# A change to a kernel

A Trainium2 kernel in raw Bass. Each change is traced through the code before it is run; then its result is given, and at the end why.

## The inputs

From the reference program:

~~~python
D_MODEL = 1024
BATCH = 1
SEQ = 512
DEPTH = 1
MIX_WIDTH = D_MODEL
ATTN_WIDTH = D_MODEL // 2
GDN_WIDTH = MIX_WIDTH - ATTN_WIDTH
DIFF_HEAD_DIM = 128
DIFF_QK_DIM = DIFF_HEAD_DIM // 2
DIFF_HEADS = ATTN_WIDTH // DIFF_HEAD_DIM
ATTN_BLOCK = 128
GDN_HEAD_DIM = 128
GDN_HEADS = GDN_WIDTH // GDN_HEAD_DIM
CONV_WIDTH = 4
GDN_CHUNK = 64
IN_COLS = 3 * ATTN_WIDTH + 4 * GDN_WIDTH + 2 * GDN_HEADS
N_KEYS = 128
N_EXPERTS = N_KEYS * N_KEYS
PEER_HEADS = 8
PEER_TOPK = 16
PEER_KEY_DIM = 256
PEER_HALF = PEER_KEY_DIM // 2
PEER_BLOCK = 128
MOD_CHUNKS = 6
NORM_EPS = 1e-6
NEG_INF = -1e30
kernel_name = "hymba_diffattn_gdn_peer_layer"
_drawn_inputs = setup_inputs
def setup_inputs(seed: int = 0) -> dict:
    key = jax.random.key(seed)
    ks = jax.random.split(key, 24)
    D = D_MODEL
    def nrm(k, shape, scale):
        return jax.random.normal(k, shape, jnp.float32) * scale
    dt = jnp.exp(jax.random.uniform(ks[10], (DEPTH, GDN_HEADS), jnp.float32,
                                    minval=math.log(1e-3), maxval=math.log(1e-1)))
    return {
        "x": nrm(ks[0], (BATCH, SEQ, D), 1.0),
        "c": nrm(ks[1], (BATCH, D), 1.0),
        "w_mod": nrm(ks[2], (DEPTH, D, MOD_CHUNKS * D), 0.5 * D ** -0.5),
        "b_mod": nrm(ks[3], (DEPTH, MOD_CHUNKS * D), 0.01),
        "pre_mix_gain": 1.0 + nrm(ks[4], (DEPTH, D), 0.02),
        "post_mix_gain": 1.0 + nrm(ks[5], (DEPTH, D), 0.02),
        "pre_ffn_gain": 1.0 + nrm(ks[6], (DEPTH, D), 0.02),
        "post_ffn_gain": 1.0 + nrm(ks[7], (DEPTH, D), 0.02),
        "w_in": nrm(ks[8], (DEPTH, D, IN_COLS), D ** -0.5),
        "conv_w": nrm(ks[9], (DEPTH, CONV_WIDTH, 3 * GDN_WIDTH), CONV_WIDTH ** -0.5),
        "a_log": jnp.log(jax.random.uniform(ks[11], (DEPTH, GDN_HEADS), jnp.float32,
                                             minval=1.0, maxval=16.0)),
        "dt_bias": dt + jnp.log(-jnp.expm1(-dt)),
        "lambda_q1": nrm(ks[12], (DEPTH, DIFF_QK_DIM), 0.1),
        "lambda_k1": nrm(ks[13], (DEPTH, DIFF_QK_DIM), 0.1),
        "lambda_q2": nrm(ks[14], (DEPTH, DIFF_QK_DIM), 0.1),
        "lambda_k2": nrm(ks[15], (DEPTH, DIFF_QK_DIM), 0.1),
        "attn_norm_gain": 1.0 + nrm(ks[16], (DEPTH, DIFF_HEAD_DIM), 0.02),
        "gdn_norm_gain": 1.0 + nrm(ks[17], (DEPTH, GDN_HEAD_DIM), 0.02),
        "w_out": nrm(ks[18], (DEPTH, MIX_WIDTH, D), MIX_WIDTH ** -0.5),
        "w_query": nrm(ks[19], (DEPTH, D, PEER_HEADS * PEER_KEY_DIM), D ** -0.5),
        "sub_keys": nrm(ks[20], (DEPTH, PEER_HEADS, 2, N_KEYS, PEER_HALF), PEER_HALF ** -0.5),
        "expert_down": nrm(ks[21], (DEPTH, N_EXPERTS, D), D ** -0.5),
        "expert_up": nrm(ks[22], (DEPTH, N_EXPERTS, D), D ** -0.5),
    }
def setup_inputs(seed=0):
    import zlib
    import numpy as np
    out = dict(_drawn_inputs(seed))
    spreads = {}
    factors = {'post_ffn_gain': 8.0, 'lambda_q2': 4.591, 'gdn_norm_gain': 3.018}
    for name, (base, spread) in spreads.items():
        noise = np.random.default_rng([zlib.crc32(name.encode()), seed]).standard_normal(out[name].shape)
        drawn = base * np.exp(spread * noise) if base else spread * noise
        out[name] = __import__('jax').numpy.asarray(drawn.astype(out[name].dtype))
    for name, factor in factors.items():
        out[name] = (out[name] * factor).astype(out[name].dtype)
    return out
~~~

## The kernel

This version passes the check below. Parts that the changes do not touch are left out, as marked.

~~~python
import math
from contextlib import ExitStack
import concourse.bass as bass
from concourse import mybir
F32 = mybir.dt.float32
F32R = mybir.dt.float32r
BF16 = mybir.dt.bfloat16
I32 = mybir.dt.int32
U32 = mybir.dt.uint32
ALU = mybir.AluOpType
ACT = mybir.ActivationFunctionType
AX_X = mybir.AxisListType.X
# ... lines 13 to 16 left out
NB = SEQ // P
# ... lines 18 to 31 left out
T_VA, T_Z, T_KQ, T_GDN, T_OUT, T_QUERY = 0, 4, 8, 16, 28, 36
# ... lines 33 to 58 left out
GDN_ORDER = (4, 5, 6, 7, 0, 1, 2, 3, 8, 9, 10, 11)
# ... lines 60 to 64 left out
def build(nc, x, c, mod_tiles, mod_bias_col, gain_cols, in_tiles,
# ... lines 66 to 71 left out
    with ExitStack() as ctx:
        def sem(name):
            return ctx.enter_context(nc.semaphore(name))
# ... lines 75 to 88 left out
        small = at("small", [P, 64], F32)
# ... lines 90 to 146 left out
        whi_x = at("whi_x", [P, 2, D // 2], F32R, k_at - 4 * SEQ * 4)
        wlo_x = at("wlo_x", [P, 2, D // 2], F32R)
        whi_y = at("whi_y", [P, 2, D // 2], F32R, k_at + 4 * SEQ * 4)
        wlo_y = at("wlo_y", [P, 2, D // 2], F32R)
        LT = at("LT", [P, NB, 512], F32, acts)
        LM = at("LM", [P, NB, 512], F32)
        QKT = at("QKT", [P, NB, 512], F32)
        wT = at("wT", [P, NB, 512], F32)
        egT = at("egT", [P, NB, 512], F32, cursor[0] - NB * 512 * 4)
        carried = vbeta[:, 0, :]
        E = vbeta
        v_copy = {10: state, 11: vnew}
        def out_weights(n):
            if n % 4 >= 2:
                return ((whi_x, wlo_x), (whi_y, wlo_y))[n % 4 - 2]
            return (whi[:, n % SPLIT, :].rearrange("p (a n) -> p a n", a=2),
                    wlo[:, n % SPLIT, :].rearrange("p (a n) -> p a n", a=2))
        def o_hi(k):
            return act_hi[:, k, :] if k < 4 else act_lo[:, k - 4, :]
        def o_lo(k):
            return act_hi[:, k + 4, :] if k < 4 else act_lo[:, k, :]
        M_NOT_AFTER, M_NOT_U, M_U, M_FIRST, MT = 0, 1, 2, 3, 4
        def mask4(m):
            return masks[:, m, :].unsqueeze(1).to_broadcast([P, H, P])
        def by_head(ap):
            return ap.rearrange("p (h n) -> p h n", h=H)
        conv_w = mrow[:, 0:48].rearrange("p (n j) -> p n j", n=12)
        hgain = mrow[:, 48:50]
        lam_in = mrow[:, 304:560]
        lam = mrow[:, 560:564]
        eps_t = small[:, 0:1]
        ssq = small[:, 4:8]
        rstd = small[:, 8:12]
# ... lines 180 to 189 stand in the diff
        CEXP_STEPS = (2, 3, 5, 6)
        SUMS_AT = 10
        ROW_BANK = (3, 4, 5, 2)
        GRAM_BANK = (6, 0, 3, 4)
        T1_BANK = (5, 2, 3, 4)
        def g16(i):
            return gsm[:, 16 * i:16 * i + 16]
        g_last = gsm[:, 144:160]
        sums = gsm[:, 216:264]
        cum, cum_last, k_sums, q_sums = (gsm[:, 216 + 16 * i:232 + 16 * i] for i in range(4))
        o_ms = gsm[:, 176:208]
        def heads(g0):
            return o_ms.rearrange("p (b g) -> p b g", b=NB)[:, :, g0:g0 + 4]
        alog4 = gsm[:, 208:212]
        dt4 = gsm[:, 212:216]
        bank = [ctx.enter_context(nc.psum_tensor(f"bank{i}", [P, 512], F32)) for i in range(8)]
        cursor[0] = phase
        S = at("S", [P, NB, 2 * PH, P], F32)
        keys = at("keys", [P, 2 * PH, P], F32)
        qTs = at("qTs", [P, 2, SEQ], F32)
        hfl2 = at("hfl2", [P, 4, SEQ], F32)
        modf = at("modf", [P, 8, D], F32, phase + 32 * 1024)
        zeros = at("zeros", [P, NB * SEQ], F32, kq)
        cursor[0] = phase + 64 * 1024
        whi4 = at("whi4", [P, WSLOT, D], F32R)
        wlo4 = at("wlo4", [P, WSLOT, D], F32R)
        late = cursor[0]
        aout = at("aout", [P, 2, SEQ], F32)
        cand = at("cand", [P, PH, 256], F32)
        match = at("match", [P, PH, TOPK, TOPK], BF16)
        topf = at("topf", [P, 2 * PH, TOPK], BF16)
        best = at("best", [P, PH, TOPK], F32)
        pos = at("pos", [P, P], U32)
# ... lines 223 to 253 left out
        tokcol = small[:, 60:64]
# ... lines 255 to 257 left out
        s_used = sem("split_used")
# ... lines 259 to 284 left out
        s_kq = sem("attn_kq_copied")
        s_nat = sem("natural_tiles_copied")
        s_ba = sem("ba_done")
        s_gcol = sem("gate_columns")
        s_gsp = sem("gate_rows")
        s_gate = sem("gate_rows_copied")
        s_bas = sem("ba_weights_split")
        s_baT = sem("ba_columns")
        s_bac = sem("ba_columns_copied")
        s_sq = sem("qk_squares")
        s_l2 = sem("q_norm_sums")
        s_l2r = sem("qk_norm_logs")
        s_ce = sem("q_decays_exp")
        s_vc = sem("last_v_tiles_copied")
        s_lam = sem("lambda_sums_then_gdn_rows")
        s_lame = sem("lambda_exp_then_gdn_rows_exp")
        s_sc = sem("attn_scores")
        s_mx = sem("attn_max")
        s_ex = sem("attn_exp")
        s_pd = sem("attn_diff")
        s_pt = sem("attn_transposed")
        s_ptc = sem("attn_transposed_copied")
        s_av = sem("attn_values")
        s_oa = sem("attn_out_copied")
        s_gcol2 = sem("gdn_log_columns")
        s_row = sem("gdn_decay_rows")
        s_du = [sem("gdn_decay_args"), sem("gdn_decay_args_transposed")]
        s_de = sem("gdn_decay_exp")
        s_kg = sem("gdn_grams")
        s_tc = sem("inv_T_transpose_copied")
        s_tm = sem("inv_T_updated")
        s_tr = sem("inv_T_transposed")
        s_t0 = sem("inv_first_T")
# ... lines 318 to 323 stand in the diff
        s_td = sem("inv_T_ready")
        s_uw = sem("gdn_uw")
        s_uwc = sem("gdn_uw_copied")
        s_t1 = sem("inv_first_T_transposed")
        s_qg = sem("q_decayed")
        s_car = sem("scan_state_decayed")
        s_osq = sem("gdn_head_squares")
        s_asq = sem("attn_head_squares_then_roots")
        s_ams = sem("attn_mean_squares_then_inverse_roots")
        s_ona = sem("attn_heads_normed")
        s_wS = sem("scan_wS")
        s_vn = sem("scan_vnew")
        s_kv = sem("scan_kv")
        s_qkv = sem("scan_outputs")
        s_st = sem("scan_state")
        s_oc = sem("scan_out_copied")
        s_oms = sem("head_mean_squares")
        s_omr = sem("head_roots")
        s_on = sem("heads_normed")
        s_oT = sem("o_transposed")
        s_ohi = sem("o_hi")
        s_olo = sem("o_lo")
        s_xr = sem("x_again_landed")
        s_rx = sem("x1_inverse_root")
        s_yg = sem("y_gated")
        s_x1 = [sem(f"x1_ready{b}") for b in range(NB)]
        s_x1o = sem("x1_stored")
        s_key = sem("keys_landed")
        s_qT = sem("query_copied")
        s_qs = sem("key_scores")
        s_S = sem("key_scores_copied")
        s_act = sem("gelu_done")
        s_ast = [sem(f"act_stored{i}") for i in range(2)]
# ... lines 357 to 393 left out
        def _(sp):
# ... lines 395 to 422 left out
            for n in range(T_KQ, T_OUT):
                for m in range(4 * n - 16, min(4 * n - 12, 40)):
                    load_mod(m)
                load_raw(n, in_tiles[n if n < T_GDN else T_GDN + GDN_ORDER[n - T_GDN]])
            for n in range(4):
                load_raw(T_OUT + n, out_tiles[n])
# ... lines 429 to 432 left out
            for n in range(4, 8):
                load_raw(T_OUT + n, out_tiles[n])
# ... lines 435 to 449 left out
            def down_tiles(t0, count):
                with sp.Fori(0, count // 4) as i:
                    for j in range(4):
                        t = i * 4 + (t0 + j)
# ... lines 454 to 474 left out
                sp.wait_ge(s_ast[r], 16 * (N_TILES // 2))
            def up_tile(t, j, raw_more, gates_more):
                slot = (T_UP + AHEAD + j) % RAW
                if raw_more:
                    sp.wait_ge(s_lo, t + (T_UP + AHEAD - RAW + 1))
                    dq(raw[:, slot, :], expert_tiles[t + (N_TILES + AHEAD)]).then_inc(s_raw[slot], 16)
                if gates_more:
                    sp.wait_ge(s_cf, t + RAW)
                    gates_in(t + 2 * RAW - 1, (j + RAW - 1) % RAW)
            for r in range(RAW - 1):
                sp.wait_ge(s_cf, r + 1)
                gates_in(r + RAW, r)
            with sp.Fori(0, N_TILES // 4 - 2) as i:
                for j in range(4):
                    up_tile(i * 4 + j, j, True, True)
            for b in range(NB):
                dq(x1[:, b, :], x1_dram[b]).then_inc(s_x1l, 16)
            for t in range(N_TILES - 8, N_TILES):
                up_tile(t, t % 4, t + AHEAD < N_TILES, t + 2 * RAW - 1 < N_TILES)
            for b in FINISH:
                for half in range(2):
                    if b == FINISH[-1] or half == 0:
                        sp.wait_ge(s_yo[b], half + 1)
                    if b == FINISH[-1]:
                        w = slice(half * 512, (half + 1) * 512)
                        dq(out[b][:, w], yo[:, b, w]).then_inc(s_out, 16)
                    elif half == 0:
                        dq(out[b], yo[:, b, :]).then_inc(s_out, 16)
            sp.wait_ge(s_out, 16 * (NB + 1))
        @block.gpsimd
        def _(pool):
            g = nc.gpsimd
# ... lines 507 to 512 stand in the diff
                   allow_small_or_imprecise_dtypes=True)
            g.iota(iota16[:], pattern=[[1, TOPK]], base=0, channel_multiplier=0,
                   allow_small_or_imprecise_dtypes=True)
            g.iota(iotaN[:], pattern=[[1, P]], base=0, channel_multiplier=0,
                   allow_small_or_imprecise_dtypes=True)
            g.iota(tokcol, pattern=[[P, NB]], base=0, channel_multiplier=1,
                   allow_small_or_imprecise_dtypes=True)
            g.drain()
            g.affine_select(out=ident[:], in_=ident[:], compare_op=ALU.not_equal, fill=1.0, base=0,
                            pattern=[[-1, P]], channel_multiplier=1).then_inc(s_pool, 1)
            def lo(n, j):
                pool.wait_ge(s_hi, n + 1)
                g.tensor_tensor(wlo[:, j % SPLIT, :], raw[:, j % RAW, :],
                                whi[:, j % SPLIT, :].bitcast(F32), ALU.subtract).then_inc(s_lo, 1)
            def lows(t0, t1):
                with pool.Fori(0, (t1 - t0) // RAW) as i:
                    for j in range(RAW):
                        lo(i * RAW + (t0 + j), t0 + j)
            def by_head(ap):
                return ap.rearrange("p (h n) -> p h n", h=H)
            pool.wait_ge(s_lo, T_KQ)
# ... lines 534 to 539 stand in the diff
                q = qkvT[:, 0:H, t * P:(t + 1) * P]
                last = g.tensor_tensor(q, q, by_head(egT[:, t, :]), ALU.mult)
            last.then_inc(s_qg, 1)
            for n in range(T_OUT, T_OUT + 2):
                lo(n, n)
            pool.wait_ge(s_uw, NB)
            for c in range(NCH - 1):
                pool.wait_ge(s_st, c + 1)
                g.tensor_tensor(by_head(carried), by_head(state[:]),
                                g_last[:, 4 * c:4 * c + 4].unsqueeze(2).to_broadcast([P, H, P]),
                                ALU.mult).then_inc(s_car, 1)
            for n in range(T_OUT + 2, T_QUERY):
                pool.wait_ge(s_hi, n + 1)
                h, l = out_weights(n)
                g.tensor_tensor(l[:], raw[:, n % RAW, :].rearrange("p (a n) -> p a n", a=2),
                                h[:].bitcast(F32), ALU.subtract).then_inc(s_lo, 1)
            lows(T_QUERY, T_DOWN)
            for n in range(T_DOWN, T_DOWN + POOL_DOWN):
                pool.wait_ge(s_hi, n + 1)
                g.tensor_tensor(wlo4[:, n % WSLOT, :], raw[:, n % RAW, :],
                                whi4[:, n % WSLOT, :].bitcast(F32), ALU.subtract).then_inc(s_lo, 1)
            act_cells = act_dram.rearrange("n p s -> (n p s)").unsqueeze(1)
            expert_rows = expert_tiles.rearrange("n p d -> (n p) d")
            gate_cells = gate_flat.unsqueeze(1)
            pool.wait_ge(s_zst, 16 * TD * P // (NB * SEQ))
            for b in range(NG):
                for k in range(PICKS):
                    if k % MGROUP == 0:
                        pool.wait_ge(s_mrg, (b * PICKS + k) // MGROUP + 1)
                    q = (b * PICKS + k) // SGROUP
                    if k % SGROUP == 0 and q >= 2:
                        pool.wait_ge(s_sct[q % 2], 16 * SGROUP * (q // 2))
                    paced = [FIRST_PACED + m * (LAST_PACED - FIRST_PACED) // (NG * PICKS)
# ... lines 573 to 604 left out
        def _(act):
            sc = nc.scalar
            def hi(n):
# ... lines 608 to 611 left out
                if n >= SPLIT:
                    act.wait_ge(s_used, n - SPLIT + 1)
# ... lines 614 to 681 left out
            act.wait_ge(s_used, T_KQ - 1)
# ... lines 683 to 685 left out
            act.wait_ge(s_used, T_KQ)
            for b in range(NB):
                sc.activation(zs[:, b, :], bank[4 + b][:], ACT.Silu).then_inc(s_nat, 1)
            def kq_copy(n):
                act.wait_ge(s_used, n + 1)
# ... lines 691 to 706 left out
            def exps(i):
                act.wait_ge(s_mx, i + 1)
                n = (i % NB + 1) * P
                for m in range(2):
                    last = sc.activation(pr[:, i % 2, m, 0:n], pr[:, i % 2, m, 0:n], ACT.Exp,
                                         bias=asm[:, i % 2, 2 + m:3 + m],
                                         accum_out=asm[:, i % 2, 4 + m:5 + m])
                last.then_inc(s_ex, 1)
            def copy_t(i):
                act.wait_ge(s_pt, i + 1)
                if i >= 2:
                    act.wait_ge(s_av, i - 1)
                n = (i % NB + 1) * P
                sc.copy(pT[:, i % 2, 0:n], bank[6][:, 0:n]).then_inc(s_ptc, 1)
            for s in range(T_OUT - SLOT0):
                if s <= H * NB:
                    hi(SLOT0 + s + 2)
                if SLOT0 + s < T_GDN:
                    kq_copy(SLOT0 + s)
                if s == H * NB:
                    act.wait_ge(s_used, T_OUT - 1)
                    sc.copy(v_copy[10][:], bank[T_OUT % 2][:]).then_inc(s_vc, 1)
                    act.wait_ge(s_oa, SUMS_AT + 1)
                    sc.activation(k_sums, k_sums, ACT.Ln, bias=eps_t).then_inc(s_l2r, 1)
                    act.wait_ge(s_l2, 1)
                    sc.activation(q_sums, bank[2][:, 0:16], ACT.Ln, bias=eps_t).then_inc(s_l2r, 1)
                if s < H * NB:
                    exps(s)
                if 1 <= s <= H * NB:
                    copy_t(s - 1)
                if s in (10, 14):
                    g = (s - 10) // 4
                    c0 = GDN_ORDER[4 * g]
                    act.wait_ge(s_conv, 4 * g + 4)
                    sc.activation(qkvT[:, c0:c0 + 4, :], qkvT[:, c0:c0 + 4, :],
# ... lines 742 to 747 stand in the diff
            act.wait_ge(s_gcol2, 1)
            sc.activation(g16(G_BEXP), g16(G_B), ACT.Exp)
            sc.activation(g16(G_DEC), g16(G_DEC), ACT.Exp)
            sc.activation(g_last, cum_last, ACT.Exp)
            for t in range(NB):
                act.wait_ge(s_du[0], t + 1)
                sc.activation(E[:, t, :], E[:, t, :], ACT.Exp).then_inc(s_de, 1)
            act.wait_ge(s_used, T_OUT)
            sc.copy(v_copy[11][:], bank[(T_OUT - 1) % 2][:]).then_inc(s_vc, 1)
            def first_t(t):
                act.wait_ge(s_t1, t + 1)
                sc.copy(Tm[:, t, :], bank[T1_BANK[t]][:]).then_inc(s_td, 1)
            first_t(0)
            first_t(1)
            def c_exps(t):
                act.wait_ge(s_du[1], t + 1)
                sc.activation(QKT[:, t, :], QKT[:, t, :], ACT.Exp)
                sc.activation(egT[:, t, :], bank[7 - t % 2][:], ACT.Exp).then_inc(s_ce, 1)
            def silu_v(h):
                act.wait_ge(s_conv, 9 + h)
                last = sc.activation(qkvT[:, 8 + h, :], qkvT[:, 8 + h, :], ACT.Silu)
                if h == H - 1:
                    last.then_inc(s_silu, 1)
            def head_squares(b, g0, junk):
                for g in range(g0, g0 + H):
                    last = sc.activation(junk[:, b, (g % H) * HD:(g % H + 1) * HD],
                                         onat[:, b, g * HD:(g + 1) * HD], ACT.Square,
                                         accum_out=o_ms[:, 8 * b + g:8 * b + g + 1])
                return last
            for n in range(6 * NB):
                t = n % NB
                act.wait_ge(s_pp, n + 1)
# ... lines 780 to 789 left out
                if n == VK_STEPS[0]:
                    hi(T_OUT + 1)
# ... lines 792 to 799 left out
                if n == VK_STEPS[0] + 2:
# ... lines 801 to 837 left out
            def out_hi(n):
                raw_wait(act, n)
                if n >= T_OUT + 4:
                    act.wait_ge(s_used, n - 3)
                sc.copy(out_weights(n)[0][:], raw[:, n % RAW, :].rearrange("p (a n) -> p a n", a=2)
                        ).then_inc(s_hi, 1)
            out_hi(T_OUT + 2)
            out_hi(T_OUT + 3)
            for k in range(4, KD):
                o_rounded(k)
                if k % 2 == 0:
                    out_hi(T_OUT + 2 + k // 2)
# ... lines 850 to 853 left out
            out_hi(T_OUT + 6)
            out_hi(T_OUT + 7)
# ... lines 856 to 863 left out
            for b in range(NB):
                if b < NB - 1:
                    act.wait_ge(s_yb, b + 1)
                else:
                    act.wait_ge(s_used, T_QUERY)
# ... lines 869 to 886 left out
            for n in range(16):
                act.wait_ge(s_used, T_QUERY + n + 1)
# ... lines 889 to 897 left out
            def hi_of_down(i, j, t0):
                n = T_DOWN + 3 + t0 + j
                act.wait_ge(s_raw[n % RAW], i * 16 + 16 * (n // RAW + 1))
                sc.copy(whi4[:, n % WSLOT, :], raw[:, n % RAW, :]).then_inc(s_hi, 1)
            def gelu_of(i, j, t0, guarded=True):
                act.wait_ge(s_used, i * 4 + (T_DOWN + t0 + j + 1))
                if guarded:
                    act.wait_ge(s_ast[j % 2], i * 32 + 16 * ((t0 + j) // 2))
                sc.activation(aout[:, j % 2, :], bank[DOWN_BANK[j]][:], ACT.Gelu).then_inc(s_act, 1)
            def down_tiles(t0, count):
                with act.Fori(0, count // 4) as i:
                    for j in range(4):
                        hi_of_down(i, j, t0)
                        gelu_of(i, j, t0)
# ... lines 912 to 937 left out
            def up_ahead(t, i, j, more):
                if more:
                    act.wait_ge(s_used, t + T_UP)
# ... lines 941 to 965 left out
        def _(pe):
# ... lines 967 to 969 left out
            def column_tile(slot, out_bank, h_low=None, whi=whi, wlo=wlo, between=None):
# ... lines 971 to 980 left out
                last.then_inc(s_used, 1)
            def natural_tile(slot, q, banks):
# ... lines 983 to 991 left out
                last.then_inc(s_used, 1)
# ... lines 993 to 1025 left out
            def scores(i):
# ... lines 1027 to 1033 left out
                if i >= 2:
                    pe.wait_ge(s_mx, i - 1)
# ... lines 1036 to 1062 left out
            def norm_sums(c0, to, w0):
                for t in range(NB):
                    for h in range(H):
                        w = w0 + 4 * t + h
                        last = mm(to[:, w:w + 1], l2r[:, c0 + h, t * P:(t + 1) * P], ones[:, 0:1],
# ... lines 1068 to 1078 left out
            def grams():
                for t in range(NB):
# ... lines 1081 to 1084 left out
                    for h in range(H):
                        last = mm(bank[GRAM_BANK[t]][:, hs(h)], qkvT[:, 4 + h, blk(t)], qkvT[:, 4 + h, blk(t)],
                                  start=True, stop=True)
                    last.then_inc(s_kg, 1)
            for s in range(T_OUT - SLOT0):
# ... lines 1090 to 1095 left out
                if n == T_OUT - 1:
                    pe.wait_ge(s_gcol2, 1)
                    pe.wait_ge(s_mx, H * NB)
# ... lines 1099 to 1108 left out
                if s == H * NB:
                    pe.wait_ge(s_sq, 8)
                    pe.wait_ge(s_mx, H * NB - 1)
# ... lines 1112 to 1115 left out
                    values(s - 2)
            def first_transposes(t):
                pe.wait_ge(s_t0, t + 1)
                for h in range(H):
                    last = nc.tensor.transpose(bank[T1_BANK[t]][:, hs(h)], TT[:, t, hs(h)], ident[:])
                last.then_inc(s_t1, 1)
            def c_rows(t):
                if t == 0:
                    pe.wait_ge(s_gcol2, 2)
                    pe.wait_ge(s_oa, H * NB)
                elif t >= 2:
                    pe.wait_ge(s_ce, t - 1)
                rows_of(G_C, t, bank[7 - t % 2])
            first_transposes(0)
            first_transposes(1)
            c_rows(0)
            def qk_products(t):
                if t < 2:
                    pe.wait_ge(s_ce, 3 + t)
                else:
                    pe.wait_ge(s_vtd, t - 1)
                for h in range(H):
                    last = mm(bank[7 - t % 2][:, hs(h)], qkvT[:, 4 + h, blk(t)], qkvT[:, h, blk(t)],
                              start=True, stop=True)
                last.then_inc(s_kg, 1)
            def vk_transposes(t):
                if t == 0:
                    pe.wait_ge(s_silu, 3)
                pe.wait_ge(s_vtd, NB + t)
                for h in range(H):
                    nc.tensor.transpose(bank[6][:, hs(h)], qkvT[:, 8 + h, blk(t)], ident[:])
                for h in range(H):
                    last = nc.tensor.transpose(bank[7][:, hs(h)], qkvT[:, 4 + h, blk(t)], ident[:])
                last.then_inc(s_vt, 1)
            def level_p(n):
                t = n % NB
                pe.wait_ge(s_lm, n + 1)
                if n < NB:
                    pe.wait_ge(s_td, n + 1)
                    if n == 1:
                        pe.wait_ge(s_vc, 2)
                else:
                    pe.wait_ge(s_tm, n - NB + 1)
                if n >= 2:
                    pe.wait_ge(s_pc, n - 1)
                for h in range(H):
                    last = mm(bank[t % 2][:, hs(h)], LM[:, t, hs(h)], Tm[:, t, hs(h)], start=True, stop=True)
                last.then_inc(s_pp, 1)
            def level_t(n):
                k, t = divmod(n, NB)
                pe.wait_ge(s_pc, n + 1)
                if n < NB:
                    pe.wait_ge(s_td, min(n + 2, NB))
                else:
                    pe.wait_ge(s_tc, n - NB + 1)
                if n >= 2:
                    pe.wait_ge(s_tm, n - 1)
                for h in range(H):
                    last = mm(bank[2 + t % 2][:, hs(h)], TT[:, t, hs(h)], PM[:, t, hs(h)],
                              start=True, stop=True)
                last.then_inc(s_tt, 1)
            def t_transposes(n):
                t = n % NB
                pe.wait_ge(s_tm, n + 1)
                if n == 0:
                    pe.wait_ge(s_td, NB)
                if n >= 2:
                    pe.wait_ge(s_tc, n - 1)
                for h in range(H):
                    last = nc.tensor.transpose(bank[4 + t % 2][:, hs(h)], Tm[:, t, hs(h)], ident[:])
                last.then_inc(s_tr, 1)
            def join_p(t):
                n = 5 * NB + t
                pe.wait_ge(s_tm, 4 * NB + t + 1)
                pe.wait_ge(s_pc, n - 1)
                for h in range(H):
                    last = mm(bank[t % 2][CJ:P, h * CJ:(h + 1) * CJ], LT[:, t, h * HD + CJ:(h + 1) * HD],
                              Tm[:, t, h * HD:h * HD + CJ], start=True, stop=True)
                last.then_inc(s_pp, 1)
# ... lines 1195 to 1205 left out
            for n in range(6 * NB + 1):
# ... lines 1207 to 1222 left out
                if n in VK_STEPS:
                    vk_transposes(VK_STEPS.index(n))
# ... lines 1225 to 1282 left out
            def out_tile(n):
                split_wait(n)
                pe.wait_ge(s_olo, 2 * (n - T_OUT) + 2)
                h, l = out_weights(n)
                for b in range(NB):
                    if n == T_OUT and b == 2:
                        pe.wait_ge(s_oc, NCH)
                    for kk in range(2):
                        k = 2 * (n - T_OUT) + kk
# ... lines 1292 to 1294 left out
                last.then_inc(s_used, 1)
            for n in range(T_OUT, T_OUT + 2):
                out_tile(n)
                for k in range(2 * (n - T_OUT) + 4, 2 * (n - T_OUT) + 6):
                    head_transposes(k)
            for n in range(T_OUT + 2, T_OUT + 4):
                out_tile(n)
            for b in range(NB):
                for q in range(4):
                    n = T_OUT + 4 + q
# ... lines 1305 to 1313 left out
                    if b == NB - 1:
                        last.then_inc(s_used, 1)
# ... lines 1316 to 1375 left out
            def up_tile(t, j, start):
# ... lines 1377 to 1383 left out
                last.then_inc(s_used, 1)
# ... lines 1385 to 1400 left out
        def _(dve):
            v = nc.vector
            tt, ts, stt = v.tensor_tensor, v.tensor_scalar, v.scalar_tensor_tensor
# ... lines 1404 to 1413 left out
            for k in range(6):
                ts(xk[:, k * P:(k + 1) * P], xo, k, None, ALU.logical_shift_right)
            v.drain()
            ts(masks[:, M_FIRST, :], xk[:, 0:P], 1, None, ALU.is_equal)
            ts(masks[:, MT:MT + 6, :], xk[:, 0:6 * P].rearrange("p (k n) -> p k n", k=6), 1, None,
               ALU.is_equal)
            v.drain()
            tt(masks[:, MT:MT + 6, :], masks[:, MT:MT + 6, :],
               lt.unsqueeze(1).to_broadcast([P, 6, P]), ALU.mult)
            tt(masks[:, M_FIRST, :], masks[:, M_FIRST, :], lt, ALU.mult)
            ts(masks[:, M_NOT_AFTER, :], lt, -1.0, -NEG, ALU.add, ALU.mult)
            ts(masks[:, M_NOT_U, :], masks[:, M_U, :], -1.0, -NEG, ALU.add, ALU.mult)
            ts(negm[:], rel[:], 0.0, NEG, ALU.is_lt, ALU.mult).then_inc(s_xij, 1)
# ... lines 1427 to 1447 left out
            def low(half, k, buf):
                dve.wait_ge(s_hhi, KD * half + k + 1)
                tt(act_lo[:, k, :], buf[:, k % 4, :], act_hi[:, k, :].bitcast(F32),
                   ALU.subtract).then_inc(s_hlo, 1)
            def weight_low(n):
                dve.wait_ge(s_hi, n + 1)
                tt(wlo[:, n % SPLIT, :], raw[:, n % RAW, :], whi[:, n % SPLIT, :].bitcast(F32),
                   ALU.subtract).then_inc(s_lo, 1)
# ... lines 1456 to 1461 left out
            for q in range(4):
                for m in range(4 * q, 4 * q + 4):
                    mod_tile(m)
                    if m == 0:
# ... lines 1466 to 1468 left out
                        for b in range(2, NB):
                            last = ts(xn[:, b, :], xn[:, b, :], rstd[:, b:b + 1], None, ALU.mult)
# ... lines 1471 to 1482 left out
            tt(baw_lo[:], baw[:], baw_hi[:].bitcast(F32), ALU.subtract).then_inc(s_bas, 1)
# ... lines 1484 to 1486 left out
            def conv_part(n, ps, j):
                c = GDN_ORDER[n]
                o = qkvT[:, c, :]
                if j == 3:
                    return ts(o, ps, conv_w[:, c, 3:4], None, ALU.mult)
# ... lines 1492 to 1495 left out
            def conv(n):
                dve.wait_ge(s_used, T_GDN + n + 1)
# ... lines 1498 to 1506 left out
            ts(hgain[:, 0:1], hgain[:, 0:1], 1.0 - LAMBDA_INIT, None, ALU.mult)
# ... lines 1508 to 1511 left out
            dve.wait_ge(s_lame, 1)
            tt(lam[:, 2:3], lam[:, 0:1], lam[:, 1:2], ALU.subtract)
            v.drain()
            ts(lam[:, 2:3], lam[:, 2:3], LAMBDA_INIT, -1.0, ALU.add, ALU.mult)
            dve.wait_ge(s_ba, 1)
            ba = bank[3][:, 0:32].rearrange("p (t c) -> p t c", t=NB)
            def th(ap):
                return ap.rearrange("p (t h) -> p t h", t=NB)
            v.tensor_copy(th(g16(G_BETA)), ba[:, :, 0:4])
            tt(th(g16(G_Y)), ba[:, :, 4:8], dt4.unsqueeze(1).to_broadcast([P, NB, H]), ALU.add)
            v.drain()
            stt(out=g16(G_AY), in0=g16(G_Y), scalar=-1.0, in1=g16(G_Y), op0=ALU.mult,
                op1=ALU.max).then_inc(s_lam, 1)
            dve.wait_ge(s_lame, 2)
            ts(g16(G_BETA), g16(G_BETA), 1.0, None, ALU.add)
            ts(g16(G_LNB), g16(G_LNB), -1.0, LOG_FLOOR, ALU.mult, ALU.max)
            stt(out=g16(G_SP), in0=g16(G_Y), scalar=0.0, in1=g16(G_SP), op0=ALU.max, op1=ALU.add)
            v.drain()
            v.reciprocal(g16(G_BETA), g16(G_BETA))
            stt(out=th(g16(G_LOG)), in0=th(g16(G_SP)), scalar=-1.0,
                in1=alog4.unsqueeze(1).to_broadcast([P, NB, H]), op0=ALU.mult, op1=ALU.mult)
            def biased(i):
                h, b = divmod(i, NB)
                n = (b + 1) * P
                if b == 0:
                    stt(out=bias[:, h % 2, :], in0=rel[:], scalar=-(2.0 ** (-8.0 * (h + 1) / H)),
                        in1=negm[:], op0=ALU.mult, op1=ALU.add)
                    v.drain()
                dve.wait_ge(s_sc, i + 1)
                if i >= 2:
                    dve.wait_ge(s_pt, i - 1)
                for m in range(2):
                    v.tensor_tensor_reduce(out=pr[:, i % 2, m, 0:n], in0=bank[2 + 2 * (i % 2) + m][:, 0:n],
# ... lines 1545 to 1551 stand in the diff
                a = asm[:, i % 2, 4:6]
                v.reciprocal(a, a)
                v.drain()
                tt(a[:, 1:2], a[:, 1:2], lam[:, 2:3], ALU.mult)
                ts(pr[:, i % 2, 0, 0:n], pr[:, i % 2, 0, 0:n], a[:, 0:1], None, ALU.mult)
                v.drain()
                stt(out=pr[:, i % 2, 0, 0:n], in0=pr[:, i % 2, 1, 0:n], scalar=a[:, 1:2],
                    in1=pr[:, i % 2, 0, 0:n], op0=ALU.mult, op1=ALU.add).then_inc(s_pd, 1)
            def attn_out(i):
                h, b = divmod(i, NB)
                dve.wait_ge(s_av, i + 1)
                if i == SUMS_AT:
                    v.tensor_copy(sums, bank[7][:, P:P + 48])
                v.tensor_copy(onat[:, b, h * HD:(h + 1) * HD],
                              bank[7][:, 0:HD]).then_inc(s_oa, 1)
            def k_columns():
                dve.wait_ge(s_l2r, 1)
                stt(out=g16(G_A), in0=k_sums, scalar=0.5, in1=cum, op0=ALU.mult, op1=ALU.add)
                tt(g16(G_B), cum, g16(G_LNB), ALU.add)
                v.drain()
                stt(out=g16(G_B), in0=k_sums, scalar=-0.5, in1=g16(G_B), op0=ALU.mult, op1=ALU.add)
                tt(g16(G_DEC), cum_last, g16(G_A), ALU.subtract).then_inc(s_gcol2, 1)
            def q_column():
                dve.wait_ge(s_l2r, 2)
                stt(out=g16(G_C), in0=q_sums, scalar=-0.5, in1=cum, op0=ALU.mult, op1=ALU.add)
                v.drain()
                ts(g16(G_C), g16(G_C), math.log(HD ** -0.5), None, ALU.add).then_inc(s_gcol2, 1)
            def decay_args(out, t, row_bank, mask):
                for h in range(H):
                    w = slice(h * HD, (h + 1) * HD)
                    last = stt(out=out[:, t, w], in0=bank[row_bank][:, w],
                               scalar=g16(G_A)[:, 4 * t + h:4 * t + h + 1], in1=masks[:, mask, :],
                               op0=ALU.subtract, op1=ALU.add)
                return last
            v.drain()
            for s in range(T_OUT - SLOT0):
                if 3 <= s <= H * NB + 1:
                    attn_out(s - 3)
                if s < H * NB:
                    biased(s)
                if s == H * NB:
                    k_columns()
                for m in range(EARLY + 2 * s, min(EARLY + 2 * s + 2, 40)):
                    mod_tile(m)
                if EARLY + 2 * s == 38:
                    mod_columns(1, 0, KD)
                if T_GDN <= SLOT0 + s < T_OUT - 2:
                    conv(SLOT0 + s - T_GDN)
                if s < H * NB:
                    difference(s)
            for t in range(NB):
                dve.wait_ge(s_row, t + 1)
                decay_args(E, t, ROW_BANK[t], M_NOT_AFTER).then_inc(s_du[0], 1)
            attn_out(H * NB - 1)
            q_column()
# ... lines 1607 to 1613 stand in the diff
                tt(by_head(TT[:, t, :]), ident[:].unsqueeze(1).to_broadcast([P, H, P]),
                   by_head(TT[:, t, :]), ALU.subtract).then_inc(s_t0, 1)
            def c_args(t):
                dve.wait_ge(s_row, NB + t + 1)
                decay_args(QKT, t, 7 - t % 2, M_NOT_U).then_inc(s_du[1], 1)
            def decayed_qk(t):
                dve.wait_ge(s_ce, t + 1)
                dve.wait_ge(s_kg, NB + t + 1)
# ... lines 1622 to 1629 stand in the diff
                for t in pair:
                    level_factors(t)
                v.drain()
                for t in pair:
                    first_level(t)
# ... lines 1635 to 1644 stand in the diff
                tt(by_head(vbeta[:, t, :]), by_head(bank[6][:]), bc(g16(G_BETA), t), ALU.mult)
                tt(by_head(kbeg[:, t, :]), by_head(bank[7][:]), bc(g16(G_BEXP), t), ALU.mult)
                tt(by_head(kdec[:, t, :]), by_head(bank[7][:]), bc(g16(G_DEC), t),
                   ALU.mult).then_inc(s_vtd, 1)
            def updated(n):
                k, t = divmod(n, NB)
                dve.wait_ge(s_tt, n + 1)
                tt(Tm[:, t, :], Tm[:, t, :], bank[2 + t % 2][:], ALU.subtract).then_inc(s_tm, 1)
            def joined(t):
                dve.wait_ge(s_tt, 5 * NB + t + 1)
                ts(by_head(TT[0:CJ, t, :])[:, :, CJ:HD],
                   bank[2 + t % 2][0:CJ, 0:H * CJ].rearrange("p (h n) -> p h n", h=H), -1.0, None,
                   ALU.mult).then_inc(s_td, 1)
            for n in range(5 * NB):
                updated(n)
                if n + 1 in CROW_STEPS:
                    c_args(CROW_STEPS.index(n + 1) + 1)
                for m, steps in CONV_STEPS.items():
                    if n in steps:
                        if n == steps[0]:
                            dve.wait_ge(s_vc, m - 9)
                        last = conv_part(m, v_copy[m][:], 3 - steps.index(n))
                        if n == steps[-1]:
                            last.then_inc(s_conv, 1)
                if n == CONV_STEPS[11][-1]:
                    v.drain()
                    v.memset(state[:], 0.0).then_inc(s_st, 1)
                if n in QK_STEPS:
                    decayed_qk(QK_STEPS.index(n))
                if n in VK_STEPS:
                    if n == VK_STEPS[0]:
                        dve.wait_ge(s_asq, 1)
                        ts(heads(0), heads(0), 1.0 / HD, EPS, ALU.mult, ALU.add).then_inc(s_ams, 1)
                    scaled_vk(VK_STEPS.index(n))
                if n == VK_STEPS[3]:
                    dve.wait_ge(s_asq, 2)
                    v.reciprocal(heads(0), heads(0))
                if n + NB < 5 * NB:
                    v.drain()
                    masked(n + NB)
            for t in range(NB):
                joined(t)
            for b in range(NB):
                o = by_head(onat[:, b, 0:512])
                tt(o, o, o_ms[:, 8 * b:8 * b + 4].unsqueeze(2).to_broadcast([P, H, P]),
                   ALU.mult).then_inc(s_ona, 1)
            def mean_squares(t):
                dve.wait_ge(s_osq, t + 1)
                rows = o_ms[:, 8 * t + 4:8 * t + 8]
                ts(rows, rows, 1.0 / HD, EPS, ALU.mult, ALU.add).then_inc(s_oms, 1)
# ... lines 1695 to 1698 left out
            def normed_heads(t):
# ... lines 1700 to 1704 left out
                tt(by_head(o), by_head(o), rows.unsqueeze(2).to_broadcast([P, H, P]),
                   ALU.mult).then_inc(s_on, 1)
            def o_remainder(k):
                dve.wait_ge(s_ohi, k + 1)
                stt(out=o_lo(k), in0=bank[6 + k % 2][:], scalar=hgain[:, k // 4:k // 4 + 1],
                    in1=o_hi(k).bitcast(F32), op0=ALU.mult, op1=ALU.subtract).then_inc(s_olo, 1)
            dve.wait_ge(s_uwc, NB)
            for c in range(NCH):
                dve.wait_ge(s_wS, c + 1)
                tt(vnew[:], u[:, c, :], bank[0][:], ALU.subtract).then_inc(s_vn, 1)
# ... lines 1715 to 1734 left out
            def block_mean(b):
# ... lines 1736 to 1738 left out
                ts(rstd[:, b:b + 1], rstd[:, b:b + 1], 1.0 / D, EPS, ALU.mult, ALU.add).then_inc(s_ym, 1)
# ... lines 1740 to 1746 left out
            def x1_mean(b):
                dve.wait_ge(s_ssq, 3 + b)
                ts(rx[:, b:b + 1], ssq[:, b:b + 1], 1.0 / D, EPS, ALU.mult, ALU.add).then_inc(s_msq, 1)
# ... lines 1750 to 1769 left out
            ts(xs2[:, NB - 1, :], xn[:, NB - 1, :], rx[:, NB - 1:NB], None, ALU.mult).then_inc(s_xs1, 1)
            for k in range(0, KD, 2):
# ... lines 1772 to 1774 left out
                ts(hfl2[:, (k + 1) % 4, :], bank[4 + (k + 1) % 4][:], acol[:, 1, k + 1:k + 2], bcol[:, 1, k + 1:k + 2],
# ... lines 1776 to 1779 left out
            def splits(count):
                for _ in range(count):
# ... lines 1782 to 1785 left out
                    tt(wlo4[:, n % WSLOT, :], raw[:, n % RAW, :], whi4[:, n % WSLOT, :].bitcast(F32),
                       ALU.subtract).then_inc(s_lo, 1)
# ... lines 1788 to 1821 left out
            def sparse_picks():
                ts(idx_row[:], esp[:], float(N_TILES * P), None, ALU.add)
                ts(idx_act[:], esp[:], float(SEQ), tokcol[:, NG:NB], ALU.mult, ALU.add)
                v.tensor_copy(gsp[:], pick[:, 2, :]).then_inc(s_idx, 1)
            def merge(b):
# ... lines 1827 to 1830 left out
                ts(cell[:], esp[:], float(TD), tokcol[:, b:b + 1], ALU.mult, ALU.add)
                ts(spare[:], iotaN[:], float(P), tokcol[:, b:b + 1], ALU.mult, ALU.add)
                v.drain()
                v.tensor_copy(first_f[:], first_u[:])
                stt(out=spare[:], in0=spare[:], scalar=float(CELLS + b * P * (PICKS - 1)), in1=cell[:],
                    op0=ALU.add, op1=ALU.subtract)
# ... lines 1837 to 1882 left out
            def retrieve(b):
# ... lines 1884 to 1893 left out
                tt(best[:], best[:], gsum[:, 0:PH].unsqueeze(2).to_broadcast([P, PH, TOPK]),
                   ALU.subtract).then_inc(s_best, 1)
                flat = match[:].rearrange("p h k a -> p (h k) a")
                for m, (op, arg) in enumerate([(ALU.logical_shift_right, 4), (ALU.bitwise_and, 15)]):
                    ts(posi[:], pos[:], arg, None, op)
# ... lines 1899 to 1941 left out
            def clo_of(t):
                dve.wait_ge(s_chi, t + 1)
                tt(clo[:, t % WSLOT, :], coef[:, t % WSLOT, :], chi[:, t % WSLOT, :].bitcast(F32),
                   ALU.subtract).then_inc(s_clo, 1)
            def add_row(k):
# ... lines 1947 to 1954 left out
                if k == 0:
                    ts(ysp[:], rows[:, 0, :], c, None, ALU.mult).then_inc(s_axpy, 1)
# ... lines 1957 to 1979 left out
            def finish(n):
# ... lines 1981 to 1989 left out
                ts(rstd[:, b:b + 1], rstd[:, b:b + 1], 1.0 / D, EPS, ALU.mult, ALU.add).then_inc(s_ym, 1)
# ... lines 1991 to 2055 left out
~~~

## The check

Each version is built for the chip and then run in the instruction-level simulator with its race detector on. The run must end, and the outputs must be finite and agree with the reference within bounds. A version can fail by a data race, a semaphore race, a deadlock, NaN or inf, wrong values, a read of memory that it has not written, or a refusal by the build. The simulator fills memory that was never written with NaN and refuses most reads of bytes that still belong to an earlier tile.

## Change 1, to the kernel above

~~~diff
--- before.py
+++ after.py
@@ -180,10 +180,11 @@
         ssq2 = small[:, 32:40]
         asm = small[:, 40:52].rearrange("p (s v) -> p s v", s=2)
         rx = small[:, 56:60]
+        none2 = small[:, 52:54]
         G_BETA, G_Y, G_AY, G_SP, G_LNB, G_A, G_DEC, G_BEXP, G_LOG = range(9)
         G_C, G_B = G_Y, G_AY
         QK_STEPS = (6, 7, 8, 9)
-        VK_STEPS = (10, 12, 14, 16)
+        VK_STEPS = (11, 13, 15, 17)
         V_STEPS = (6, 7, 8, 9)
         CONV_STEPS = {10: (2, 3, 4, 5), 11: (5, 6, 7, 8)}
         CROW_STEPS = (1, 4, 5)
@@ -318,6 +319,7 @@
         s_vt = sem("gdn_vk_transposed")
         s_vtd = sem("gdn_qk_and_vk_scaled")
         s_lm = sem("inv_masked")
+        s_lt = sem("inv_L_ready")
         s_pp = sem("inv_P")
         s_pc = sem("inv_P_copied")
         s_tt = sem("inv_update")
@@ -507,6 +509,7 @@
             g.memset(ident[:], 0.0)
             g.memset(ones[:], 1.0)
             g.memset(small[:, 0:1], EPS)
+            g.memset(none2, 0.0)
             g.iota(xij[:, 0, :], pattern=[[0, P]], base=0, channel_multiplier=1)
             g.iota(xij[:, 1, :], pattern=[[1, P]], base=0, channel_multiplier=0)
             g.iota(rel[:], pattern=[[-1, 512]], base=384, channel_multiplier=1,
@@ -534,6 +537,11 @@
             lows(T_KQ, T_OUT)
             pool.wait_ge(s_sc, H * NB)
             g.memset(zeros[:], 0.0).then_inc(s_zm, 1)
+            pool.wait_ge(s_used, T_OUT)
+            for t in range(NB):
+                pool.wait_ge(s_lt, t + 1)
+                g.tensor_tensor(by_head(LM[:, t, :]), by_head(LT[:, t, :]), mask4(MT + 1), ALU.mult
+                                ).then_inc(s_lm, 1)
             pool.wait_ge(s_kg, 2 * NB)
             pool.wait_ge(s_ce, NB)
             for t in range(NB):
@@ -742,6 +750,9 @@
                                   ACT.Silu).then_inc(s_silu, 1)
                     if g == 0:
                         act.wait_ge(s_modu, 40)
+                if s in (11, 14):
+                    g = (s - 11) // 3
+                    c0 = GDN_ORDER[4 * g]
                     act.wait_ge(s_silu, g + 1)
                     for n in range(c0, c0 + 4):
                         sc.activation(l2r[:, n, :], qkvT[:, n, :], ACT.Square).then_inc(s_sq, 1)
@@ -1545,7 +1556,7 @@
                                            in1=bias[:, h % 2, 512 - n:512], scale=1.0, scalar=-3e38,
                                            op0=ALU.add, op1=ALU.max, accum_out=asm[:, i % 2, m:m + 1])
                 v.drain()
-                ts(asm[:, i % 2, 2:4], asm[:, i % 2, 0:2], -1.0, None, ALU.mult).then_inc(s_mx, 1)
+                tt(asm[:, i % 2, 2:4], none2, asm[:, i % 2, 0:2], ALU.subtract).then_inc(s_mx, 1)
             def difference(i):
                 n = (i % NB + 1) * P
                 dve.wait_ge(s_ex, i + 1)
@@ -1607,7 +1618,7 @@
             def level_factors(t):
                 dve.wait_ge(s_kg, t + 1)
                 dve.wait_ge(s_de, t + 1)
-                tt(LT[:, t, :], E[:, t, :], bank[GRAM_BANK[t]][:], ALU.mult)
+                tt(LT[:, t, :], E[:, t, :], bank[GRAM_BANK[t]][:], ALU.mult).then_inc(s_lt, 1)
             def first_level(t):
                 tt(by_head(TT[:, t, :]), by_head(LT[:, t, :]), mask4(M_FIRST), ALU.mult)
             def first_inverse(t):
@@ -1622,8 +1633,7 @@
                 tt(QKT[:, t, :], QKT[:, t, :], bank[7 - t % 2][:], ALU.mult).then_inc(s_vtd, 1)
             def masked(n):
                 k, t = divmod(n, NB)
-                if k >= 1:
-                    dve.wait_ge(s_pp, n - NB + 1)
+                dve.wait_ge(s_pp, n - NB + 1)
                 tt(by_head(LM[:, t, :]), by_head(LT[:, t, :]), mask4(MT + 1 + k), ALU.mult).then_inc(s_lm, 1)
             for t0 in (0, 2):
                 pair = (t0, t0 + 1)
@@ -1635,10 +1645,6 @@
                 v.drain()
                 for t in pair:
                     first_inverse(t)
-                if t0 == 0:
-                    dve.wait_ge(s_used, T_OUT)
-                for t in pair:
-                    masked(t)
             c_args(0)
             def scaled_vk(t):
                 dve.wait_ge(s_vt, t + 1)
~~~

### Trace

1. The hunks in order:
 - `none2 = small[:, 52:54]` is added, and `VK_STEPS` goes from (10, 12, 14, 16) to (11, 13, 15, 17).
 - A semaphore `s_lt` is added.
 - Pool does `g.memset(none2, 0.0)`.
 - After the `zeros` memset, Pool waits `s_used >= T_OUT`. It then writes `LM[:, t, :]` for t = 0..3, each after `s_lt >= t + 1`, and increments `s_lm`.
 - ACT squares into `l2r` move from s = 10, 14 to s = 11, 14.
 - The negation of the row maxima becomes `tt(none2 - asm[0:2])`.
 - `level_factors` increments `s_lt`.
 - `masked` waits on `s_pp` unconditionally.
 - The DVE loses its `s_used >= T_OUT` wait and masked(0..3).

2. Does `none2` overlap a neighbour? `asm` is columns 40:52, `none2` 52:54, `rx` 56:60 and `tokcol` 60:64. The printed names leave it alone. Pool writes it before `g.drain()` and the `s_pool` increment, in the same group as `small[:, 0:1]` and `xij`. The DVE's mask work derives from `xij` (its wait is among lines left out) and precedes `biased`. The two tensor inputs are both in SBUF, in `small`, starting at the same partition, and the result 0 - max equals -max. The `v.drain()` stands before the read of `asm[0:2]`. Closed.

3. Do the moved squares starve a reader? For s = 11, g = 0 and `s_silu >= 1` was incremented at s = 10. For s = 14, g = 1 and the second Silu is issued just above in the same trip. `s_sq` gets 4 at s = 11 and 8 at s = 14. The q sums need 8 at PE s = 16, after the last. The k sums must be in bank 7 before `attn_out(10)` at DVE s = 13; the PE lines issuing them are left out, and nothing printed shows a cycle.

4. What did the removed DVE wait protect? After it came masked(0..3), the LT and TT writes for t = 2, 3, and `c_args(0)` into QKT. LT, LM and QKT lie from `acts` on and may lie over operands of the last column tile. ACT's `hi(SLOT0 + s + 2)` stops at s = 16, followed later by `hi(T_OUT + 1)`, so SLOT0 + 18 = 28 and SLOT0 = 10. The last PE trip is s = 17, with tile 27 and values(15). On the DVE `attn_out(H * NB - 1)` waits `s_av >= 16` before any `level_factors`. The Trainium skill says MATMULs start and complete in program order, so tile 27 has finished reading by then if its call sits before `values(15)` in its own trip, which is among lines left out. `c_args(0)` additionally waits `s_row >= 5`, which PE gives after the loop. These writes likely stay ordered.

5. Pool's new block: inputs are LT (DVE, released by `s_lt` t + 1) and the mask row MT + 1 = 5, written by the DVE long before. All operands are SBUF, so Pool may touch them. LM's old readers are covered by `s_used >= 28`. Pool reaches the block after `lows(T_KQ, T_OUT)` and `s_sc >= 16`, neither of which depends on `s_lm`. PE's level_p(0) then gets `s_lm >= 1`. No cycle appears.

6. VK steps: the DVE handles n = 11, 13, 15, 17, all below 20. `vk_transposes(t)` waits `s_vtd >= 4 + t`; the four QK increments come at n = 6..9 and VK ones follow in order. On PE the same constant selects the trip, and ACT's use of `VK_STEPS[0]` shifts along with it. The first `ts(heads(0))` moves with it too, and `s_ams` has its waiter in ACT lines left out. No failure follows from the printed lines.

7. Who increments `s_lm` now? Pool gives four increments for t = 0..3. The DVE gives one per masked(n), n = 4..19. Before the change one engine, in order, gave all twenty, and level_p(n) waits `s_lm >= n + 1`. Is every DVE increment ordered after Pool's fourth?

8. Run masked(4), k = 1, t = 0. It follows updated(0), which waits `s_tt >= 1`, from level_t(0). masked(4) itself waits `s_pp >= 4 - 4 + 1 = 1`, from level_p(0). level_p(0) needs `s_lm >= 1`, Pool's first increment only. level_t(0) waits `s_pc >= 1` and `s_td >= 2`; neither comes from Pool. The PE loop is `range(6 * NB + 1)`, 25 trips for 24 level_p and 24 level_t, which fits level_t(n - 1) following level_p(n); its call lines are left out. Under that order level_t(0) follows level_p(1), adding `s_lm >= 2`. So masked(4) is known to follow Pool's second increment and no later one.

9. Does the DVE meet Pool some other way first? Between `level_factors(3)` and updated(0) it has `c_args(0)`, waiting on PE's `s_row`, and no wait on anything Pool increments after t = 1. `s_lt` runs from the DVE to Pool, the wrong direction for this. The drain in the DVE stream covers only that engine.

10. Middle trip: with Pool at t = 2 still multiplying, `s_lm` is 2. masked(4) may complete and make it 3. PE's level_p(2) waits `s_lm >= 3` and `s_pc >= 1`, `s_td >= 3`. The value 3 can be Pool's t = 2 or the DVE's masked(4). In the latter case level_p(2) reads `LM[:, 2, :]` while Pool writes it. Likewise level_p(3) needs 4, reachable as Pool three plus DVE one.

11. Could the buffer rotation save it? masked(4) writes `LM[:, 0, :]`, which level_p(0) has finished reading, so that data access is ordered. masked(6) waits `s_pp >= 3`, but level_p(2) may itself have been released by the wrong increment. By the last DVE trip, masked(19), `s_lm` totals 20, so the count is right only in sum.

12. Weighing: the memory moves, `none2`, the squares and the VK steps close as far as printed. The fault is `s_lm` fed by Pool and the DVE with no order between Pool's third and fourth increments and the DVE's first. On a schedule where Pool is quick the values come out right, so wrong numbers are not certain; the ambiguous wait exists on every schedule. The data race on `LM[:, 2, :]` is its consequence. The forecast is a semaphore race on `s_lm`.

Verdict before the run: it fails with a semaphore race (chance of passing: 12 in 100).

### Result

The version failed with a semaphore race.

~~~text
SemaphoreRace: DVE (I-8037) increments semaphore 178:inv_masked from 4 to 5 and is not ordered after PE (I-5395)'s wait for it >= 3, which can be met by Pool (I-794) (incremented it to 3) and also by this update: on hardware the wait may pass after either.
~~~

## Trying a fix

Steps 7 to 10 found this fault. PE (I-5395) is `level_p(2)`, waiting for `inv_masked` >= 3; Pool (I-794) is its t = 2 increment to 3; DVE (I-8037), 4 to 5, is the change's unordered follow-up, `masked(4)`. DVE increments must follow Pool's fourth; waiting there needs no extra semaphore.

~~~diff
--- before.py
+++ after.py
@@ -1634,4 +1634,6 @@
             def masked(n):
                 k, t = divmod(n, NB)
+                if n == NB:
+                    dve.wait_ge(s_lm, NB)
                 dve.wait_ge(s_pp, n - NB + 1)
                 tt(by_head(LM[:, t, :]), by_head(LT[:, t, :]), mask4(MT + 1 + k), ALU.mult).then_inc(s_lm, 1)
~~~

Before `masked(4)` only Pool can raise `s_lm`, so the DVE wait for 4 puts all sixteen DVE increments after the increments that each early PE wait counts. Totals stay at 20, and `level_p` keeps its thresholds. Pool's fourth needs only `s_lt >= 4` and `s_used >= T_OUT`, both independent of `masked(4)`, so no cycle is expected. The remaining risk is a hidden fault in the later VK steps or their left-out waiters. Chance of passing: 85 in 100.

The patched version passed the check.

The run confirms the repair in the simulator; the patched version was not run on a chip. The wait cures the fault: it gives up only the overlap of `masked(4)` and the DVE's work after it with Pool's last two products, and keeps all of the change. The forecast's "must follow Pool's fourth" holds while both engines raise `s_lm` and `level_p` keeps its thresholds; an order after `level_p(3)`'s wait on `s_lm`, the last of PE's four early ones, would give it as well. The forecast's "needs only" is false: Pool first also passes `pool.wait_ge(s_sc, H * NB)` and the `s_hi` waits of its `lo` calls, none depending on `masked(4)`. The VK steps were not tested alone.

## Why change 1 failed

The rule comes from how a wait for at least a count works: an increment that it did not count is safe when ordered after the wait, or after the increments that the wait counted. The DVE's first had neither order.

A chip would be harmed on a bad schedule (not run): engines run independently, so `level_p(2)` could read `LM[:, 2, :]` before Pool had finished it. Before change 1 the DVE alone made all twenty increments in program order.

The trace in hindsight. The forecast was right. Step 8 decided it by running masked(4) and finding it tied to no Pool increment past the second; step 10 then named the very wait that the message reports. One count in step 8 is false: PE cannot make 24 `level_p` calls, because `level_p(20)` would wait `s_lm >= 21` and only twenty increments exist. The P products are twenty `level_p` and four `join_p`, which has no `s_lm` wait. The 24 `level_t` calls are false in the same way: `level_t(22)` would wait `s_tm >= 21`, and `updated` gives twenty. The conclusion does not rest on either count. Step 8 inferred the order of level_t(0) and level_p(1) from `range(6 * NB + 1)`, as the calls are left out. Steps 8 and 9 pass over `c_args(1)`, which stands between updated(0) and masked(4) and waits `s_row >= 6`; the PE line that gives it is left out, and the message shows that it does not put masked(4) after `level_p(2)`'s wait. Steps 3, 4 and 6 also rest on unprinted lines: the k sums, the place of tile 27's call in its trip, and the waiter of `s_ams`. The patched version keeps the moved squares, `none2` and the new VK steps, and leaves the DVE's own `s_used` wait out, and its run found no fault in those parts. Its new wait ties only `masked(4)` and what follows on the DVE to Pool; the LT, TT and QKT writes of step 4 still come before it.

To carry over. When part of a loop's work moves to another engine but keeps incrementing the same semaphore, check for each wait on it whether every increment that the wait does not count is ordered after the wait or after the increments that it counts.
